# A change to a kernel

A Trainium2 kernel in Tile. Each change is traced through the code before it is run; then its result is given, and at the end why.

## The inputs

From the reference program:

~~~python
D_MODEL = 1024
BATCH = 1
SEQ = 256
DEPTH = 2
HEAD_DIM = 64
ATTN_WIDTH = D_MODEL
N_Q_HEADS = ATTN_WIDTH // HEAD_DIM
N_KV_HEADS = N_Q_HEADS // 4
Q_PER_KV = N_Q_HEADS // N_KV_HEADS
KV_WIDTH = N_KV_HEADS * HEAD_DIM
WINDOW = 128
ATTN_BLOCK = 128
D_INNER = D_MODEL
SSM_HEAD_DIM = 64
N_SSM_HEADS = D_INNER // SSM_HEAD_DIM
N_SSM_GROUPS = 2
SSM_HEADS_PER_GROUP = N_SSM_HEADS // N_SSM_GROUPS
D_STATE = 128
CONV_WIDTH = 4
CHUNK = 128
CONV_CH = D_INNER + 2 * N_SSM_GROUPS * D_STATE
MIX_WIDTH = ATTN_WIDTH + D_INNER
IN_SPLITS = tuple(int(s) for s in np.cumsum([ATTN_WIDTH, KV_WIDTH, KV_WIDTH, ATTN_WIDTH, D_INNER, CONV_CH]))
IN_WIDTH = IN_SPLITS[-1] + N_SSM_HEADS
DEEPNORM_ALPHA = (2.0 * DEPTH) ** 0.25
DEEPNORM_BETA = (8.0 * DEPTH) ** -0.25
LN_EPS = 1e-5
RMS_EPS = 1e-5
DEPTH_2 = 1
GRID_W = 64
EPS = 1e-6
D_CONV = 1024
CONV_WIDTH_2 = 3
N_HEADS = 8
N_KV_HEADS_2 = 2
HEAD_DIM_2 = 128
AXIS_DIM = HEAD_DIM_2 // 2
ROPE_THETA = 10000.0
Q_BLOCK = 128
def setup_inputs(seed=0):
    out = dict(first_inputs(seed))
    for name, value in second_inputs(seed + 1).items():
        if name != "x":
            out[name + "_2"] = value
    for name, value in third_inputs(seed + 2).items():
        if name != "x":
            out[name + "_3"] = value
    return out
def setup_inputs(seed=0):
    import zlib
    import numpy as np
    out = dict(_drawn_inputs(seed))
    spreads = {}
    factors = {'conv_b': 3.544,
     'ssm_norm_w': 3.882,
     'sinks': 4.005,
     'q_norm_g_2': 8.0,
     'k_norm_g_2': 8.0,
     'b_ada_3': 7.264,
     'norm_w_3': 7.271,
     'q_lora_norm_w_3': 8.0,
     'kv_lora_norm_w_3': 8.0,
     'w_uq_3': 3.139,
     'qn_nope_a_3': 8.0,
     'qn_rope_a_3': 8.0,
     'kn_nope_a_3': 8.0,
     'kn_rope_a_3': 8.0,
     'qn_b_3': 8.0,
     'kn_b_3': 8.0}
    for name, (base, spread) in spreads.items():
        noise = np.random.default_rng([zlib.crc32(name.encode()), seed]).standard_normal(out[name].shape)
        drawn = base * np.exp(spread * noise) if base else spread * noise
        out[name] = __import__('jax').numpy.asarray(drawn.astype(out[name].dtype))
    for name, factor in factors.items():
        out[name] = (out[name] * factor).astype(out[name].dtype)
    return out
~~~

## The kernel

This version passes the check below. Parts that the changes do not touch are left out, as marked.

~~~python
import math
from contextlib import ExitStack
from itertools import chain, cycle, islice, zip_longest
import numpy as np
import concourse.bass as bass
import concourse.tile as tile
from concourse import mybir
F32 = mybir.dt.float32
F32R = mybir.dt.float32r
I32 = mybir.dt.int32
AF = mybir.ActivationFunctionType
ALU = mybir.AluOpType
AX = mybir.AxisListType.X
PSUM = bass.MemoryType.PSUM
P = 128
T = 256
D = 1024
NT = T // P
NK = D // P
ALPHA = 4.0 ** 0.25
NEG = 1.0e30
GR = 2048
# ... lines 23 to 31 left out
PERM_ROPE = np.concatenate([np.arange(0, 128, 2), np.arange(1, 128, 2)])
class Packer:
    def __init__(self):
        self.parts, self.off, self.kt, self.at = [], {}, {}, 0
    def add(self, name, w, nkt, ncols):
        k, n = w.shape
        self.kt[name] = k // P
        w = w.reshape(k // P, P, n)
        out = []
        for c0 in range(0, n, ncols):
            c1 = min(n, c0 + ncols)
            for k0 in range(0, k // P, nkt):
                k1 = min(k // P, k0 + nkt)
                g = np.ascontiguousarray(w[k0:k1, :, c0:c1].transpose(1, 0, 2)).reshape(-1)
                out.append((self.at, k0, k1 - k0, c0, c1 - c0))
                self.parts.append(g)
                self.at += g.size
        self.off[name] = out
    def array(self):
        return np.concatenate(self.parts)
class Cols:
    def __init__(self):
        self.parts, self.off, self.n = [], {}, 0
    def add(self, name, v):
        v = np.asarray(v)
        a = v.reshape(-1, P).T
        self.off[name] = (self.n, a.shape[1])
        self.parts.append(a)
        self.n += a.shape[1]
    def array(self):
        return np.ascontiguousarray(np.concatenate(self.parts, axis=1))
class Rows:
    def __init__(self):
        self.parts, self.off, self.n = [], {}, 0
    def add(self, name, v):
        v = np.asarray(v).reshape(-1)
        self.off[name] = (self.n, v.size)
        self.parts.append(v)
        self.n += v.size
    def array(self):
        return np.ascontiguousarray(np.concatenate(self.parts or [np.zeros(1, np.float32)]))[None, :]
def consts():
    f = np.float32
    i = np.arange(P)
    c = Cols()
    c.parts.append(np.eye(P, dtype=f)); c.off["ident"] = (c.n, P); c.n += P
    c.parts.append((i[:, None] <= i[None, :]).astype(f)); c.off["U"] = (c.n, P); c.n += P
    c.parts.append((i[:, None] < i[None, :]).astype(f)); c.off["Us"] = (c.n, P); c.n += P
    c.parts.append(np.ones((P, P), f)); c.off["ones"] = (c.n, P); c.n += P
    d0 = (i[:, None] - i[None, :]).astype(f)
    j = np.arange(2 * P)
# ... lines 83 to 89 stand in the diff
    pass
def pack_block1(L, a):
    f = lambda n: np.asarray(a[n])
    w_in, w_out = f("w_in"), f("w_out")
    for l in range(2):
        w = w_in[l]
        q, k, v, za, zs, xbc, dt = np.split(w, np.cumsum([1024, 256, 256, 1024, 1024, 1536]), axis=1)
        L.pk.add(f"q{l}", q[:, PERM_ATTN], 8, 256)
        L.pk.add(f"k{l}", k, 8, 256)
        L.pk.add(f"v{l}", np.concatenate([v, dt], axis=1), 3, 272)
        L.pk.add(f"bc{l}", xbc[:, 1024:], 8, 256)
        L.pk.add(f"xs{l}", xbc[:, :1024], 8, 256)
        L.pk.add(f"za{l}", za[:, PERM_ATTN], 8, 256)
        L.pk.add(f"zs{l}", zs, 8, 256)
        wo = np.concatenate([w_out[l][1024:], w_out[l][:1024][PERM_ATTN]], axis=0)
# ... lines 105 to 113 left out
        L.rows.add(f"dtb{l}", f("dt_bias")[l])
        L.rows.add(f"alog{l}", f("a_log")[l])
        L.rows.add(f"sinks{l}", f("sinks")[l])
    L.big["lngb"] = np.ascontiguousarray(np.stack([f("ln_g"), f("ln_b")], axis=1)).reshape(2, 2 * D)
def pack_block2(L, a):
    f = lambda n: np.asarray(a[n + "_2"])[0]
    w = f("w_in")
    cb, cc, cx, q, k, v, gc, ga = np.split(w, np.cumsum([1024, 1024, 1024, 1024, 256, 256, 1024]), axis=1)
    hp = lambda m: m.reshape(m.shape[0], -1, P)[:, :, PERM_ROPE].reshape(m.shape[0], -1)
    L.pk.add("mq", hp(q), 8, 256)
    L.pk.add("mkv", np.concatenate([hp(k), v], axis=1), 4, 512)
    for i in range(4):
        s = slice(256 * i, 256 * i + 256)
# ... lines 127 to 138 left out
    L.cols.add("qng", f("q_norm_g")[PERM_ROPE])
    L.cols.add("kng", f("k_norm_g")[PERM_ROPE])
    i = np.arange(64)
    rot = np.zeros((P, P), np.float32)
    rot[i + 64, i] = -1.0
    rot[i, i + 64] = 1.0
    t = np.arange(T)
    inv = np.float32(10000.0) ** (-np.arange(0, 64, 2, dtype=np.float32) / np.float32(64))
    ang = np.concatenate([(t // 64).astype(np.float32)[:, None] * inv, (t % 64).astype(np.float32)[:, None] * inv],
                         axis=1).T
    tab = np.concatenate([rot, np.tile(np.cos(ang), (2, 1)), np.tile(np.sin(ang), (2, 1))], axis=1)
    L.big["rope2"] = np.ascontiguousarray(tab.astype(np.float32))
# ... lines 151 to 157 stand in the diff
    wm[:, 16:] = w2.reshape(16, 8, P, GR)
    L.big["wm"] = wm
def pack_block3(L, a):
    f = lambda n: np.asarray(a[n + "_3"])
    w = f("w_in")[0]
    cq, ckv, kr, ga, qb, kb, vb, fb, gb, ma, mb = np.split(
        w, np.cumsum([384, 256, 32, 512, 512, 512, 512, 8, 512, 1024]), axis=1)
    L.pk.add("ada", f("w_ada")[0], 4, 512)
    L.pk.add("kvf", np.concatenate([kr, fb, kb, vb], axis=1), 4, 356)
    L.pk.add("lora", np.concatenate([cq, ckv], axis=1), 8, 256)
    L.pk.add("ga3", ga, 8, 256)
    L.pk.add("qb", qb, 8, 256)
# ... lines 170 to 177 left out
    one = np.ones(64, np.float32)
# ... lines 179 to 186 left out
    L.rows.add("bf", f("b_f")[0])
    L.rows.add("qnr", f("qn_rope_a")[0])
    L.rows.add("knr", f("kn_rope_a")[0])
    L.big["bada"] = np.ascontiguousarray(f("b_ada")[0].reshape(6, 512))
    L.big["posn"] = np.ascontiguousarray(f("positions")[0].reshape(NT, P).T)
    i = np.arange(P)
    j = np.arange(2 * P)
    z = np.float32(0)
    q = np.concatenate([np.where(i[None, :] // 64 <= i[:, None] // 64, z, np.float32(-NEG)),
                        np.where(j[None, :] // 64 <= (i[:, None] + P) // 64, z, np.float32(-NEG)),
                        np.where(i[None, :] <= i[:, None], z, np.float32(NEG)),
                        np.where(j[None, :] <= i[:, None] + P, z, np.float32(NEG))], axis=1)
    L.big["mask3"] = np.ascontiguousarray(q.astype(np.float32))
    sel = np.zeros((P, P), np.float32)
    sel[[0, 1, 32, 64, 96]] = 1.0
# ... lines 202 to 204 left out
    inv = np.float32(10000.0) ** (-np.arange(0, 32, 2, dtype=np.float32) / np.float32(32))
    L.big["ada_c"] = np.ascontiguousarray(np.concatenate([sel, half, np.tile(inv, (P, 1))], axis=1).astype(np.float32))
class Net:
    def __init__(self, tc, L, ap, ctx, tags, raw_bufs=4, half_bufs=3, ahead=2):
        self.tc, self.nc, self.L, self.ap = tc, tc.nc, L, ap
        self.const = ctx.enter_context(tc.tile_pool(name="const", bufs=1))
# ... lines 211 to 213 left out
        self.rings = {n: cycle([f"{n}{i}" for i in range(m)]) for n, m in (("raw", raw_bufs), ("half", half_bufs))}
        self.stream = "n"
# ... lines 216 to 218 left out
        self.moe_stream([], ["raw"])
        nc = self.nc
        n = L.cst.n
        self.cst = self.const.tile([P, n], F32, name="cst")
        self.colt = self.const.tile([P, L.cols.n], F32, name="colt")
        nr = max(1, L.rows.n)
        self.rowt = self.const.tile([P, nr], F32, name="rowt")
        self.ident = self.c("ident")
        self.ones = self.c("ones")
    def consts(self):
# ... lines 229 to 231 left out
        nc.sync.dma_start(self.rowt, ap["rows"].to_broadcast([P, self.rowt.shape[1]]))
    def cut(self, t, shape):
        n = int(np.prod(shape[1:]))
        t = t[:, :n]
        if len(shape) == 3:
            t = t.rearrange("p (a b) -> p a b", a=shape[1])
# ... lines 238 to 240 left out
    def sm(self, shape, name, dt=F32):
        n = int(np.prod(shape[1:]))
        for size, bufs in ((16, 12), (64, 10 if self.stream == "s" else 4), (160, 1)):
            if n <= size:
                return self.cut(self.act.tile([P, size], dt, name=name, tag=f"{self.stream}{size}", bufs=bufs), shape)
        raise ValueError(shape)
    def tl(self, tag, shape, name, dt=F32):
        size, bufs = self.tags[tag]
        return self.cut(self.act.tile([P, size], dt, name=name, tag=tag, bufs=bufs), shape)
    def a8(self, name, tag, dt=F32):
        return self.slot(tag, name, dt)
    def c(self, name):
        o, n = self.L.cst.off[name]
        return self.cst[:, o:o + n]
# ... lines 255 to 262 left out
    def aux(self, name="aux"):
        return self.ps.tile([P, 512], F32, name=name, tag="aux", bufs=3)
    def po(self, name="o"):
        return self.ps.tile([P, 512], F32, name=name, tag="o", bufs=2)
    def slot(self, tag, name, dt=F32):
# ... lines 268 to 270 left out
    def raw(self, off, n):
        t = self.slot("raw", "raw")
        src = bass.AP(tensor=self.ap["wd"].tensor, offset=self.ap["wd"].offset + off, ap=[[n, P], [1, n]])
        self.nc.sync.dma_start(t[:, :n], src)
        return t
    def plan(self, names):
        self.todo = self.halves(names)
        self.order = []
    def halves(self, names):
        nc = self.nc
        for name in names:
            extra = list(self.extra.get(name, ()))
            left = self.count(name)
            for off, k0, nk, c0, ncol in self.L.pk.off[name]:
                t = self.raw(off, nk * ncol)
                step = GR // 2 // ncol
                for s0 in range(0, nk, step):
# ... lines 288 to 292 left out
                    src = t[:, s0 * ncol:s1 * ncol]
# ... lines 294 to 297 left out
    def prepare(self, n):
        for _ in range(n):
            nxt = next(self.todo, None)
            if nxt is not None:
                self.order.append(nxt)
# ... lines 303 to 336 left out
    def dense_t(self, name, x, nkt, evict, head=0, tail=0, done=None, side=iter(())):
        ps = {}
        parts = []
        total = self.count(name)
        for i, part in enumerate(self.weights(name)):
# ... lines 342 to 352 left out
            parts = []
    def rows_part(self, parts, tiles, x, nkt, evict, ps):
        nc = self.nc
        for k0, nk, c0, ncol, wh, wl in parts:
            step = min(512, ncol)
            for kk in range(nk):
                kt = k0 + kk
                xh, xl = x(kt)
                for t in tiles:
                    ts = slice(t * P, t * P + P)
                    for j in range(0, ncol, step):
# ... lines 364 to 369 left out
                        first, last = kt == 0, kt == nkt - 1
                        nc.tensor.matmul(o, xh[:, ts], wh[:, kk, js], start=first, stop=False, skip_group_check=True)
                        nc.tensor.matmul(o, xh[:, ts], wl[:, kk, js], start=False, stop=False, skip_group_check=True)
                        nc.tensor.matmul(o, xl[:, ts], wh[:, kk, js], start=False, stop=last, skip_group_check=True)
                        if last:
# ... lines 375 to 378 left out
    def lag(self, n):
        work, now = [], [0]
        def push(f):
            work.append((now[0] + n, f))
# ... lines 383 to 397 left out
    def rstd(self, v, shape, name):
        V = self.nc.vector
        y = self.sm(shape, name + "y")
        t = self.sm(shape, name + "t")
        V.tensor_scalar(t.bitcast(I32), v.bitcast(I32), 1, None, op0=ALU.logical_shift_right)
        V.tensor_scalar(y.bitcast(I32), t.bitcast(I32), -1.0, float(0x5F3759DF), op0=ALU.mult, op1=ALU.add)
        for _ in range(3):
            V.tensor_tensor(t, y, y, op=ALU.mult)
            V.scalar_tensor_tensor(t, t, -0.5, v, op0=ALU.mult, op1=ALU.mult)
            V.scalar_tensor_tensor(y, t, 1.5, y, op0=ALU.add, op1=ALU.mult)
        return y
    def log1p_exp_neg(self, e, shape, name):
        nc = self.nc
        w = self.sm(shape, name + "w")
        l = self.sm(shape, name + "ln")
        d = self.sm(shape, name + "d")
        r = self.sm(shape, name + "rc")
        nc.vector.tensor_scalar(w, e, 1.0, None, op0=ALU.add)
        nc.scalar.activation(l, w, AF.Ln)
        nc.vector.scalar_tensor_tensor(d, w, -1.0, e, op0=ALU.add, op1=ALU.subtract)
        nc.vector.reciprocal(r, w)
        nc.vector.tensor_tensor(d, d, r, op=ALU.mult)
        nc.vector.tensor_tensor(l, l, d, op=ALU.subtract)
        return l
    def cols_of(self, rows, evict):
        for k in range(0, NK, 4):
            pv = self.aux().rearrange("p (j q) -> p j q", j=4)
            for j in range(4):
                self.nc.tensor.transpose(pv[:, j], rows[:, (k + j) * P:(k + j + 1) * P], self.ident)
            evict(pv, k)
    def x_tile(self, rows, t, x, gain, bias=None):
        nc, V = self.nc, self.nc.vector
        xh, xl = x
        ts = slice(t * P, t * P + P)
        def ev(pv, k):
            y = None if bias is None else self.tl("ev", [P, 4, P], "xy")
            for j in range(4):
                f = k + j
                g = gain[:, f:f + 1]
                if bias is None:
                    nc.scalar.activation(xh[:, f, ts], pv[:, j], AF.Copy, scale=g)
                    V.scalar_tensor_tensor(xl[:, f, ts], pv[:, j], g, xh[:, f, ts].bitcast(F32), op0=ALU.mult,
                                           op1=ALU.subtract)
                else:
                    V.tensor_scalar(y[:, j], pv[:, j], g, bias[:, f:f + 1], op0=ALU.mult, op1=ALU.add)
            if bias is not None:
                self.split(xh[:, k:k + 4, ts], xl[:, k:k + 4, ts], y)
        self.cols_of(rows, ev)
    def new_x(self):
        return self.kt(self.a8("xh", "X", F32R)), self.kt(self.a8("xl", "Y", F32R))
    def rms_tile(self, rows, u):
        nc, V = self.nc, self.nc.vector
# ... lines 450 to 456 stand in the diff
    def silu2(self, dst, src, z):
        self.nc.scalar.activation(src, z, AF.Tanh, scale=0.5)
        self.nc.vector.scalar_tensor_tensor(dst, src, 1.0, z, op0=ALU.add, op1=ALU.mult)
    def layer1(self, l, h, x, pre, nxt):
        nc = self.nc
        V = nc.vector
        col, row = self.col, self.row
        S2 = [P, 2, T]
        xk = lambda kt: (x[0][:, kt], x[1][:, kt])
        vt = self.tl("vt", S2, "vt")
        dtr = self.sm([P, NT, 16], "dtr")
        def ev_v(ps, t, c0, n):
            nc.scalar.activation(vt[:, t], ps[:, 0:256], AF.Copy)
# ... lines 470 to 472 left out
        xsT = self.kt(self.a8("xsT", "A2"))
        bcT = self.tl("bcT", [P, 4, T], "bcT")
        cw, cb = self.cwh
        def conv(ps, f0, dst):
            u = self.tl("ev", [P, 2, T + 3], "cvin")
            V.memset(u[:, :, 0:3], 0.0)
            nc.scalar.activation(u[:, :, 3:], ps, AF.Copy)
            acc = self.tl("ev", S2, "cvacc")
# ... lines 481 to 486 left out
            th = self.tl("ev", S2, "cvth")
            nc.scalar.activation(th, acc, AF.Tanh)
            V.scalar_tensor_tensor(dst, th, 1.0, acc, op0=ALU.add, op1=ALU.mult)
        self.dense_f(f"bc{l}", x, lambda ps, m: conv(ps, 8 + m, bcT[:, m:m + 2]))
        M4 = [self.a8("M", slot).rearrange("p (q c j l) -> p q c j l", q=2, c=NT, j=4) for slot in ("A4", "A5")]
        Cs = self.a8("Cs", "A1").rearrange("p (q j l) -> p q j l", q=4, j=4)
        scan = chain(self.ssd_decays(steps[1], bcT, M4, Cs), self.ssd(l, steps, M4, Cs, xsT, bcT))
        self.dense_f(f"xs{l}", x, lambda ps, m: conv(ps, m, xsT[:, m:m + 2]), scan, 2)
        qT = self.kt(self.a8("qT", "A0"))
        kT = self.tl("kT", S2, "kT")
        self.dense_f(f"k{l}", x, lambda ps, m: nc.scalar.activation(kT, ps, AF.Copy), scan)
        self.dense_f(f"q{l}", x, lambda ps, m: nc.scalar.activation(qT[:, m:m + 2], ps, AF.Copy), scan)
        self.drain(scan)
        oT = self.kt(self.a8("oT", "A1"))
        attn = self.attention1(l, qT, kT, vt, oT)
        zs, za = self.kt(self.a8("zs", "A4")), self.kt(self.a8("za", "A5"))
        sh, sl = self.kt(self.a8("sh", "A3", F32R)), self.kt(self.a8("sl", "A6", F32R))
        self.dense_f(f"zs{l}", x, lambda ps, m: self.silu2(zs[:, m:m + 2], self.tl("ev", S2, "zth"), ps), attn)
# ... lines 505 to 507 left out
        self.dense_f(f"za{l}", x, lambda ps, m: self.silu2(za[:, m:m + 2], self.tl("ev", S2, "zth"), ps), norm)
        self.drain(norm)
        ah, al = self.kt(self.a8("ah", "A0", F32R)), self.kt(self.a8("al", "A4", F32R))
# ... lines 511 to 516 left out
        def done(t):
            self.stream = "n"
            st = self.sm([P, 2, 6], "bnst")
            mv = self.sm([P, 2], "bnmv")
            ve = self.sm([P, 1], "bnve")
            for j in range(2):
                V.bn_stats(st[:, j], h[:, t, j * 512:(j + 1) * 512])
            V.bn_aggr(mv, st)
            V.tensor_scalar(ve, mv[:, 1:2], 1e-5, None, op0=ALU.add)
            rs = self.rstd(ve, [P, 1], "ln")
            V.tensor_scalar(h[:, t], h[:, t], mv[:, 0:1], rs, op0=ALU.subtract, op1=ALU.mult)
            nxt(t)
        pre()
        self.dense_t(f"wo{l}", xo, 16, ev_o, tail=self.half_bufs + len(self.extra.get(f"wo{l}", ())), done=done)
    def attention1(self, l, qT, kT, vt, oT):
        nc, V = self.nc, self.nc.vector
        dist = self.c("dist")
        sink = self.row(f"sinks{l}")
        self.stream = "a"
        sink8 = self.sm([P, 16], "sink8")
        V.tensor_scalar(sink8, sink, 8.0, None, op0=ALU.mult)
        KS = ((0, slice(0, 128)), (1, slice(128, 384)))
        S, inv = {}, {}
        def scores(gp):
            s = S[gp] = [self.tl("s4", [P, 4, 384], "s4") for p in range(2)]
            for i in range(4):
                pp = [self.aux(), self.aux()]
# ... lines 544 to 554 left out
        def softmax(gp):
            s = S[gp]
            inv[gp] = self.sm([P, 2, 4, 2], "inv")
            for p in range(2):
                kv = 2 * gp + p
                self.stream = "a"
                mx = self.sm([P, 4, 2], "mx")
                nb = self.sm([P, 4, 2], "nb")
                es = self.sm([P, 4, 2], "es")
# ... lines 564 to 572 left out
                for i in range(4):
                    for b, ks in KS:
                        nc.scalar.activation(s[p][:, i, ks], s[p][:, i, ks], AF.Exp, bias=nb[:, i, b:b + 1], scale=0.125,
                                             accum_out=sm[:, i, b:b + 1])
# ... lines 577 to 612 left out
        nc, V = self.nc, self.nc.vector
        row = self.row
        self.stream = "s"
# ... lines 616 to 620 left out
        V.scalar_tensor_tensor(dt, dtr, 0.0, lp, op0=ALU.max, op1=ALU.add)
# ... lines 622 to 635 left out
        nc, V = self.nc, self.nc.vector
# ... lines 637 to 664 left out
        nc, V = self.nc, self.nc.vector
# ... lines 666 to 708 left out
    def gated_norm(self, l, g, z2, sh, sl):
        nc, V = self.nc, self.nc.vector
        pr = self.mm("pr")
        prv = pr.rearrange("p (g t) -> p g t", g=2)
        for gg in range(2):
# ... lines 714 to 727 left out
            rs = self.rstd(ve, [P, 2], "gn")
# ... lines 729 to 738 left out
        nc, V = self.nc, self.nc.vector
# ... lines 740 to 771 left out
    def mixer(self, h, x, done):
        nc, V = self.nc, self.nc.vector
# ... lines 774 to 793 left out
        self.stream = "s"
# ... lines 795 to 809 left out
        nc.scalar.activation(k1, pkv, AF.Copy, scale=col("kng"))
# ... lines 811 to 829 left out
        self.stream = "s"
# ... lines 831 to 834 left out
        ah, al = self.kt(self.a8("ah", "A3", F32R)), self.kt(self.a8("al", "A4", F32R))
        side = self.attention2(qT, kT, vt, sc, ah, al)
        ch, cl = self.kt(self.a8("ch", "A5", F32R)), self.kt(self.a8("cl", "A6", F32R))
        for i in range(4):
            m0 = 2 * i
            cc = self.tl("ev", S2, "ccs")
            u = self.tl("ev", [P, 2, T + 2], "cvu")
            acc = self.tl("ev", S2, "cva")
            def ev_cc(ps, m):
                nc.scalar.activation(cc, ps, AF.Copy)
# ... lines 845 to 861 left out
        gc, ga = self.kt(self.a8("gc", "A0")), self.kt(self.a8("ga", "A1"))
        self.dense_f("mgc", x, lambda ps, m: nc.scalar.activation(gc[:, m:m + 2], ps, AF.Tanh, scale=0.5))
        self.dense_f("mga", x, lambda ps, m: nc.scalar.activation(ga[:, m:m + 2], ps, AF.Tanh, scale=0.5))
        mh, ml = self.kt(self.a8("mh", "A2", F32R)), self.kt(self.a8("ml", "X", F32R))
        self.dense_f("mco", (ch, cl), lambda ps, m: V.scalar_tensor_tensor(gc[:, m:m + 2], gc[:, m:m + 2], 1.0, ps,
                                                                           op0=ALU.add, op1=ALU.mult))
        self.fetch(2)
        def ev_ao(ps, m):
            ms = slice(m, m + 2)
            V.scalar_tensor_tensor(ga[:, ms], ga[:, ms], 1.0, ps, op0=ALU.add, op1=ALU.mult)
            V.tensor_tensor(gc[:, ms], gc[:, ms], ga[:, ms], op=ALU.add)
            nc.scalar.activation(mh[:, ms], gc[:, ms], AF.Copy, scale=0.5)
            V.scalar_tensor_tensor(ml[:, ms], gc[:, ms], 0.5, mh[:, ms].bitcast(F32), op0=ALU.mult, op1=ALU.subtract)
        self.dense_f("mao", (ah, al), ev_ao)
        self.fetch(4)
        self.dense_t("mo", lambda kt: (mh[:, kt], ml[:, kt]), NK,
                     lambda ps, t, c0, n: V.tensor_tensor(h[:, t, c0:c0 + n], h[:, t, c0:c0 + n], ps, op=ALU.add),
                     tail=self.half_bufs, done=done)
    def attention2(self, qT, kT, vt, sc, ah, al):
        nc, V = self.nc, self.nc.vector
        for kv in range(2):
            pr = self.a8("pr", ("A1", "A2")[kv]).rearrange("p (h t k) -> p h t k", h=4, t=NT)
            self.stream = "a"
            mx = self.sm([P, 4, 2], "mx")
            sm = self.sm([P, 4, 2], "sm")
            for i in range(4):
                hd = 4 * kv + i
                pv = self.aux().rearrange("p (t k) -> p t k", t=NT)
                for t in range(NT):
                    nc.tensor.matmul(pv[:, t], qT[:, hd, t * P:t * P + P], kT[:, kv], start=True, stop=True)
                V.tensor_reduce(mx[:, i], pv, axis=AX, op=ALU.max)
                V.scalar_tensor_tensor(mx[:, i], mx[:, i], -1.0, sc.rearrange("p (t h) -> p h t", t=NT)[:, hd],
                                       op0=ALU.mult, op1=ALU.mult)
                for t in range(NT):
                    nc.scalar.activation(pr[:, i, t], pv[:, t], AF.Exp, bias=mx[:, i, t:t + 1],
                                         scale=sc[:, 8 * t + hd:8 * t + hd + 1], accum_out=sm[:, i, t:t + 1])
                yield
            V.reciprocal(sm, sm)
# ... lines 900 to 902 left out
            yield
            for t in range(NT):
                o = self.po("o0")
                for b in range(NT):
                    ps = self.aux()
                    for i in range(4):
                        nc.tensor.transpose(ps[:, i * P:(i + 1) * P], pr[:, i, t, b * P:(b + 1) * P], self.ident)
                    pt = self.tl("at", [P, 512], "pt")
                    nc.scalar.activation(pt, ps, AF.Copy)
                    nc.tensor.matmul(o, vt[:, b, kv * P:kv * P + P], pt, start=b == 0, stop=b == 1)
                    yield
                ov = o.rearrange("p (i q) -> p i q", i=4)
# ... lines 915 to 937 stand in the diff
            for j in range(4):
# ... lines 939 to 1007 stand in the diff
        W = self.tl("ev", [P, NT, 4, 32], "W")
        s3 = [P, 4, 32]
        for t in range(NT):
            V.tensor_tensor(S[:, t], self.c("iota")[:, None, :].to_broadcast(s3), pos4[:, t, :, None].to_broadcast(s3),
                            op=ALU.is_equal)
            V.tensor_tensor(W[:, t], S[:, t], w4[:, t, :, None].to_broadcast(s3), op=ALU.mult)
        Sv = S.rearrange("p t e s -> p t (e s)")
        Wv = W.rearrange("p t e s -> p t (e s)")
        xg = self.tl("b4", [P, NK, P], "xg")
        for k in range(0, NK, 4):
            ps = self.aux()
            for j in range(4):
# ... lines 1020 to 1022 left out
            for j in range(4):
                nc.scalar.activation(xg[:, k + j], ps[:, j * P:(j + 1) * P], AF.Copy,
                                     scale=self.col("n2g")[:, k + j:k + j + 1])
        pw = self.aux()
        for t in range(NT):
            nc.tensor.transpose(pw[:, t * P:(t + 1) * P], Wv[:, t], self.ident)
        wt = self.tl("ev", [P, T], "wt")
        V.tensor_copy(wt, pw[:, :T])
        p1, p3 = self.mm("p1"), self.mm("p3")
        for k in range(NK):
            for w, ps in ((0, p1), (1, p3)):
                raw = [x.rearrange("p (e f) -> p e f", e=2) for x in load(2 * k + w)]
                for e in range(4):
                    es = slice(32 * e, 32 * e + 32)
                    nc.tensor.matmul(ps[es], xg[:, k, es], raw[e // 2][:, e % 2], start=k == 0, stop=k == NK - 1, tile_position=(0, 32 * e))
        hs = self.tl("at", [P, 512], "hs")
        nc.scalar.activation(hs, p1, AF.Silu)
        V.tensor_tensor(hs, hs, p3, op=ALU.mult)
        ph = self.aux()
        for f in range(4):
# ... lines 1043 to 1069 stand in the diff
    def fetch(self, n):
        for _ in range(n):
            g, j = divmod(len(self.wm), 24)
# ... lines 1073 to 1081 stand in the diff
                if 24 * g + j == 383:
                    last()
                return self.wm[24 * g + j]
            return f
        for g in range(16):
# ... lines 1087 to 1097 stand in the diff
        V.tensor_copy(ni, n)
        rounds = nc.values_load(ni[0:1, 0:1], min_val=0, max_val=7)
        pos2 = self.const.tile([P, NT, 64], F32, name="pos2")
        V.tensor_scalar(pos2, pos, -32.0, None, op0=ALU.add)
        with tc.For_i(0, rounds, 1):
            with tc.For_i(0, 16, 1) as g:
                def load(j):
                    src = self.ap["wm"][bass.ds(g, 1), j].rearrange("o p n -> (o p) n")
                    t = [self.tl("s4", [P, GR // 2], "wm") for _ in range(2)]
                    for i in range(2):
                        nc.sync.dma_start(t[i], src[:, i * (GR // 2):(i + 1) * (GR // 2)])
                    return t
                es = bass.ds(g * 4, 4)
                p4 = self.sm([P, NT, 4], "p4")
                w4 = self.sm([P, NT, 4], "w4")
                V.tensor_copy(p4, pos2[:, :, es])
                V.tensor_copy(w4, Wt[:, :, es])
                self.moe_group(u, p4, w4, load, h, "b4")
            V.tensor_scalar(pos2, pos2, -32.0, None, op0=ALU.add)
    def ada(self):
        nc, V = self.nc, self.nc.vector
        ac = self.const.tile([P, P + 2 + 16], F32, name="ada_c")
        nc.gpsimd.dma_start(ac, self.ap["ada_c"])
        sel, self.half, self.inv3 = ac[:, 0:P], ac[:, P:P + 2], ac[:, P + 2:P + 18]
        cT = self.col("c3")
        adac = self.const.tile([P, 16], F32, name="adac")
        self.gate3 = self.const.tile([P, D], F32, name="gate3")
        self.shift3 = adac[:, 0:8]
        self.wsc3 = self.const.tile([P, 8], F32, name="wsc3")
        for n in range(6):
            ps = self.mm()
            for k0 in range(2):
                off, _, nk, _, ncol = self.L.pk.off["ada"][2 * n + k0]
                raw = self.raw(off, GR).rearrange("p (k c) -> p k c", k=4)
                yield
                for j in range(4):
                    nc.tensor.matmul(ps[32 * j:32 * j + 32], cT[:, 4 * k0 + j:4 * k0 + j + 1].to_broadcast([P, 32]), raw[:, j],
                                     start=k0 == 0, stop=k0 == 1, tile_position=(0, 32 * j))
                yield
            part = self.tl("ev", [P, 512], "part")
# ... lines 1138 to 1140 left out
            pb = self.aux()
            if n < 4:
                for j in range(4):
                    nc.tensor.matmul(pb[:, j:j + 1], part[:, j * P:(j + 1) * P], sel[:, 0:1], start=True, stop=True)
                V.tensor_copy(adac[:, 4 * n:4 * n + 4], pb[:, 0:4])
            else:
                nc.tensor.matmul(pb, sel, part, start=True, stop=True)
                V.tensor_copy(self.gate3[:, (n - 4) * 512:(n - 3) * 512], pb)
        V.scalar_tensor_tensor(self.wsc3, adac[:, 8:16], 1.0, self.col("nw3"), op0=ALU.add, op1=ALU.mult)
    def tables3(self):
        nc, V = self.nc, self.nc.vector
        self.stream = "s"
# ... lines 1153 to 1160 left out
        parts, rest = [], 2.0 * math.pi
        for b in (5, 13, 21, 29, 37):
            p_ = math.floor(rest * 2.0 ** b) / 2.0 ** b
            parts.append(p_)
            rest -= p_
        big = 1.5 * 2.0 ** 23
        self.cs3 = self.const.tile([P, NT, 32], F32, name="cos3")
        self.sn3 = self.const.tile([P, NT, 32], F32, name="sin3")
        for quarter, dst in ((0.25, self.cs3), (0.0, self.sn3)):
# ... lines 1170 to 1175 left out
            for p_ in parts:
# ... lines 1177 to 1184 left out
    def head_rstd(self, x, sq, n, name):
        nc, V = self.nc, self.nc.vector
        a, b = x.shape[1], x.shape[2]
        nc.scalar.activation(sq, x, AF.Square)
        ss = self.sm([P, a, b], name + "ss")
        V.tensor_reduce(ss, sq, axis=AX, op=ALU.add)
        V.tensor_scalar(ss, ss, 1.0 / n, 1e-6, op0=ALU.mult, op1=ALU.add)
        return self.rstd(ss, [P, a, b], name)
    def rotate3(self, dst, x, tmp, heads):
        V = self.nc.vector
        sh, s2 = [P, NT, heads, 32], [P, NT, heads, 16]
# ... lines 1196 to 1198 left out
        V.tensor_tensor(x, x, cs.to_broadcast(sh), op=ALU.mult)
# ... lines 1200 to 1204 left out
    def attend3(self, kind, qT, kT, v, gate2, yh, yl, mask, qsc=None, cum=None):
        nc, V = self.nc, self.nc.vector
# ... lines 1207 to 1209 left out
        def scores(hp):
            S[hp] = []
            pp = [self.aux(), self.aux()]
# ... lines 1213 to 1217 left out
            for p in range(2):
# ... lines 1219 to 1221 left out
                mx = self.sm([P, 2], "mx3")
# ... lines 1223 to 1238 left out
                for b, ks in KS:
                    nc.scalar.activation(s[:, ks], s[:, ks], AF.Exp, bias=mx[:, b:b + 1], scale=scale,
                                         accum_out=sm[:, b:b + 1])
# ... lines 1242 to 1269 left out
    def block3(self, h, x, out):
        nc, V = self.nc, self.nc.vector
# ... lines 1272 to 1314 left out
        self.stream = "n"
        pn = self.aux("pn")
# ... lines 1317 to 1374 left out
    def fox_start(self, krf, kb, kbT, pq):
        nc, V = self.nc, self.nc.vector
        self.stream = "s"
# ... lines 1378 to 1384 left out
        V.scalar_tensor_tensor(lf, lf, 0.0, lp, op0=ALU.min, op1=ALU.subtract)
# ... lines 1386 to 1388 left out
        self.stream = "s"
# ... lines 1390 to 1399 left out
        for m in range(0, 4, 2):
            pv = self.aux().rearrange("p (m t) -> p m t", m=2)
# ... lines 1402 to 1404 left out
            nc.scalar.activation(kbT[:, m:m + 2], pv, AF.Copy, scale=self.col("knb"))
            yield
        self.stream = "s"
# ... lines 1408 to 1410 left out
        V.tensor_scalar(qsc, self.rstd(qv, [P, 16], "qbr"), 0.125, None, op0=ALU.mult)
        self.fox = qsc, cum
        yield
    def mla_start(self, qa, ka, krf, qaT, kaT):
        nc, V = self.nc, self.nc.vector
        row, col = self.row, self.col
        sqk = self.a8("sq3", "A2")[:, :1536].rearrange("p (t h d) -> p t h d", t=NT, h=8)
        rt = self.tl("at", [P, NT, 8, 32], "rt")
        s32 = [P, NT, 8, 32]
        for xa, wh in ((qa, "q"), (ka, "k")):
            self.stream = "s"
            ns = self.head_rstd(xa[:, :, :, 0:64], sqk[:, :, :, 0:64], 64, wh + "ns")
            V.tensor_tensor(xa[:, :, :, 0:64], xa[:, :, :, 0:64], ns[:, :, :, None].to_broadcast([P, NT, 8, 64]), op=ALU.mult)
            yield
        self.stream = "s"
        xr = qa[:, :, :, 64:96]
        rs = self.head_rstd(xr, sqk[:, :, :, 64:96], 32, "qrs")
        V.tensor_tensor(xr, xr, rs[:, :, :, None].to_broadcast(s32), op=ALU.mult)
        V.tensor_tensor(xr, xr, row("qnr")[:, None, None, :].to_broadcast(s32), op=ALU.mult)
        self.rotate3(xr, xr, rt, 8)
        yield
        self.stream = "s"
        k1 = krf[:, :, 0:32].rearrange("p t (o d) -> p t o d", o=1)
        rs = self.head_rstd(k1, rt[:, :, 0:1], 32, "krs")
        V.tensor_tensor(k1, k1, rs[:, :, :, None].to_broadcast([P, NT, 1, 32]), op=ALU.mult)
        V.tensor_tensor(k1, k1, row("knr")[:, None, None, :].to_broadcast([P, NT, 1, 32]), op=ALU.mult)
        self.rotate3(ka[:, :, :, 64:96], k1, rt[:, :, 0:1], 1)
        yield
        for xa, dst, g in ((qa, qaT, "q96"), (ka, kaT, "k96")):
            for hd in range(0, 8, 2):
                pv = self.aux().rearrange("p (m t) -> p m t", m=2)
# ... lines 1442 to 1444 left out
                nc.scalar.activation(dst[:96, hd:hd + 2], pv[:96], AF.Copy, scale=col(g)[:96])
                if hd % 4:
                    yield
def make_layout(a, blocks=(1, 2, 3)):
    L = Layout()
    L.pk, L.cols, L.rows, L.cst, L.big = Packer(), Cols(), Rows(), consts(), {}
    if 1 in blocks:
        x = np.asarray(a["x"])[0]
        L.big["xT"] = np.ascontiguousarray(x.T.reshape(NK, P, T).transpose(1, 0, 2))
        L.big["x"] = np.ascontiguousarray(x.reshape(NT, P, D).transpose(1, 0, 2))
# ... lines 1455 to 1459 left out
    arrays = {"wd": L.pk.array(), "cols": L.cols.array(), "rows": L.rows.array(), "cst": L.cst.array(), **L.big}
    return L, arrays
TAGS = dict(kT=(512, 1), vt=(512, 1), bcT=(1024, 1), ev=(520, 6), at=(512, 6), b4=(1024, 2), s4=(1536, 2))
# ... lines 1463 to 1465 left out
DENSE3 = (["kvf", "qb", "lora", "gb3", "ga3", "uq", "ukv", "mb3", "ma3", "brb", "bra", "out3"])
EARLY = ["A5", "A6", "A4", "A3", "A1", "A0", "half", "half", "half", "A2", "X", "raw", "raw", "raw", "raw"]
def build(tc, L, ap, out):
    with ExitStack() as ctx:
        net = Net(tc, L, ap, ctx, TAGS)
        net.extra = EXTRA
        h = net.const.tile([P, NT, D], F32, name="hres")
        net.plan(DENSE)
        x = net.block1(h)
        net.back = net.ada()
        u8 = []
        def to_route(t):
            if t == 0:
# ... lines 1479 to 1499 stand in the diff
    from concourse.bass_utils import run_bass_kernel_spmd
    L, arrays = make_layout(inputs)
    nc = bacc.Bacc("TRN2", target_bir_lowering=False, num_devices=1)
    ap, feed = {}, {}
    for n, v in arrays.items():
        feed[f"in_{n}_dram"] = v
        ap[n] = nc.dram_tensor(f"in_{n}_dram", v.shape, mybir.dt.from_np(v.dtype), kind="ExternalInput").ap()
    out = nc.dram_tensor("out_0_dram", (P, NT, D), F32, kind="ExternalOutput").ap()
    with tile.TileContext(nc) as tc:
        build(tc, L, ap, out)
    r = run_bass_kernel_spmd(nc, [feed], core_ids=[0])
    y = np.asarray(r.results[0]["out_0_dram"])
    return np.ascontiguousarray(y.transpose(1, 0, 2)).reshape(1, T, D)
~~~

## The check

Each version is built for the chip and then run in the instruction-level simulator with its race detector on. The run must end, and the outputs must be finite and agree with the reference within bounds. A version can fail by a data race, a semaphore race, a deadlock, NaN or inf, wrong values, a read of memory that it has not written, or a refusal by the build. The simulator fills memory that was never written with NaN and refuses most reads of bytes that still belong to an earlier tile. Tile gives a tile its slot at its first write; tiles of one tag take their slots in the order in which the code first writes them, while other ready work may be reordered; a deadlock over slots is found when the kernel is built.

## Change 1, to the kernel above

~~~diff
--- before.py
+++ after.py
@@ -83,7 +83,8 @@
     d1 = (i[:, None] - j[None, :] + P).astype(f)
     dm = np.concatenate([d0, d1], axis=1)
     dm = np.where((dm >= 0) & (dm < P), dm, f(NEG)).astype(f)
-    c.parts.append(np.tile(np.arange(32, dtype=f), (P, 1))); c.off["iota"] = (c.n, 32); c.n += 32
+    c.parts.append(np.tile(np.arange(1, 33, dtype=f), (P, 1))); c.off["iota"] = (c.n, 32); c.n += 32
+    c.parts.append(np.tile(np.arange(8, 0, -1, dtype=f), (P, 1))); c.off["down"] = (c.n, 8); c.n += 8
     c.parts.append(dm); c.off["dist"] = (c.n, 384); c.n += 384
     return c
 class Layout:
@@ -151,7 +152,7 @@
     wr = np.concatenate([f("w_group"), f("w_router")], axis=1)
     L.big["wr"] = np.ascontiguousarray(wr.reshape(NK, P, 72).transpose(1, 0, 2))
     w1, w3 = (f(n).reshape(16, 4, 8, P, 512).transpose(0, 2, 3, 1, 4) for n in ("w1", "w3"))
-    w2 = f("w2").reshape(16, 2, 2, 4, P, D).transpose(0, 3, 1, 4, 2, 5)
+    w2 = f("w2").reshape(16, 4, 4, P, 2, 512).transpose(0, 4, 2, 3, 1, 5)
     wm = np.empty((16, 24, P, GR), np.float32)
     wm[:, 0:16:2] = w1.reshape(16, 8, P, GR)
     wm[:, 1:16:2] = w3.reshape(16, 8, P, GR)
@@ -450,7 +451,21 @@
         ss = self.sm([P, 1], "rmss")
         nc.scalar.activation(u, rows, AF.Square, accum_out=ss)
         V.tensor_scalar(ss, ss, 1.0 / D, 1e-6, op0=ALU.mult, op1=ALU.add)
-        V.tensor_scalar(u, rows, self.rstd(ss, [P, 1], "rms"), None, op0=ALU.mult)
+        rs = self.rstd(ss, [P, 1], "rms")
+        V.tensor_scalar(u, rows, rs, None, op0=ALU.mult)
+        return rs
+    def rms_half(self, rows, u, n, ss):
+        nc, V = self.nc, self.nc.vector
+        self.stream = "n"
+        ns = slice(512 * n, 512 * n + 512)
+        s = self.sm([P, 1], "rmss")
+        nc.scalar.activation(u[:, ns], rows[:, ns], AF.Square, accum_out=s)
+        if n == 0:
+            V.tensor_scalar(s, s, 1.0 / D, 1e-6, op0=ALU.mult, op1=ALU.add)
+            ss.append(s)
+        else:
+            V.scalar_tensor_tensor(s, s, 1.0 / D, ss[0], op0=ALU.mult, op1=ALU.add)
+            V.tensor_scalar(u, rows, self.rstd(s, [P, 1], "rms"), None, op0=ALU.mult)
     def split(self, hi, lo, src, eng=None):
         self.nc.scalar.activation(hi, src, AF.Copy)
         (eng or self.nc.vector).tensor_tensor(lo, src, hi.bitcast(F32), op=ALU.subtract)
@@ -915,23 +930,20 @@
                 hs, ts = slice(4 * kv, 4 * kv + 4), slice(t * P, t * P + P)
                 nc.scalar.activation(ah[:, hs, ts], ov, AF.Copy)
                 V.tensor_tensor(al[:, hs, ts], ov, ah[:, hs, ts].bitcast(F32), op=ALU.subtract)
-    def first_max(self, x, mx, shape, name):
+    def first_max(self, x, mx, name):
         V = self.nc.vector
-        n = shape[2]
-        iota = self.c("iota")[:, None, :n].to_broadcast(shape)
-        c = self.sm(shape, name + "c")
-        i = self.sm(shape[:2], name + "i")
-        V.tensor_tensor(c, x, mx[:, :, None].to_broadcast(shape), op=ALU.is_lt)
-        V.scalar_tensor_tensor(c, c, 64.0, iota, op0=ALU.mult, op1=ALU.add)
-        V.tensor_reduce(i, c, axis=AX, op=ALU.min)
-        V.tensor_tensor(c, iota, i[:, :, None].to_broadcast(shape), op=ALU.is_equal)
+        c = self.sm([P, 8], name + "c")
+        i = self.sm([P, 1], name + "i")
+        V.scalar_tensor_tensor(c, x, mx, self.c("down"), op0=ALU.is_ge, op1=ALU.mult)
+        V.tensor_reduce(i, c, axis=AX, op=ALU.max)
+        V.tensor_scalar(c, c, i, None, op0=ALU.is_equal)
         return c
     def route_start(self):
         wr = self.tl("bcT", [P, NK, 72], "wr")
         self.nc.gpsimd.dma_start(wr, self.ap["wr"])
-        return wr, self.tl("at", [P, NT, 72], "lg")
-    def route_tile(self, u, t, wr, lg):
-        nc = self.nc
+        return wr, self.tl("at", [P, NT, 64], "A"), self.const.tile([P, NT, 64], F32, name="Wt")
+    def route_tile(self, rows, rs, t, wr, A, Wt):
+        nc, V = self.nc, self.nc.vector
         pl = self.aux("pl")
         def ev(pv, k):
             y = self.tl("ev", [P, 4, P], "uT")
@@ -939,69 +951,63 @@
                 f = k + j
                 nc.scalar.activation(y[:, j], pv[:, j], AF.Copy, scale=self.col("n2g")[:, f:f + 1])
                 nc.tensor.matmul(pl[:, :72], y[:, j], wr[:, f], start=f == 0, stop=f == NK - 1)
-        self.cols_of(u, ev)
-        nc.vector.tensor_copy(lg[:, t], pl[:, :72])
-    def route(self, lg):
-        nc, V = self.nc, self.nc.vector
+        self.cols_of(rows, ev)
         self.stream = "s"
-        s8 = [P, NT, 8]
-        b8 = lambda x: x[:, :, None].to_broadcast(s8)
-        gl = lg[:, :, 0:8]
-        gm = self.sm([P, NT], "gm")
+        lg = self.tl("at", [P, 72], "lg")
+        V.tensor_scalar(lg, pl[:, :72], rs, None, op0=ALU.mult)
+        s8 = [P, 8]
+        gl = lg[:, 0:8]
+        gm = self.sm([P, 1], "gm")
         V.tensor_reduce(gm, gl, axis=AX, op=ALU.max)
-        og = self.first_max(gl, gm, s8, "og")
-        ge = self.sm(s8, "ge")
-        pg = self.sm([P, NT], "pg")
-        V.tensor_tensor(ge, gl, b8(gm), op=ALU.subtract)
-        nc.scalar.activation(ge, ge, AF.Exp)
-        V.tensor_reduce(pg, ge, axis=AX, op=ALU.add)
-        V.reciprocal(pg, pg)
-        e4 = self.sm([P, NT, 8, 8], "e4")
+        og = self.first_max(gl, gm, "og")
+        e4 = self.tl("at", [P, 8, 8], "e4")
         sel = self.sm(s8, "sel")
-        for t in range(NT):
-            V.tensor_tensor(e4[:, t], lg[:, t, 8:72].rearrange("p (g e) -> p g e", g=8),
-                            og[:, t, :, None].to_broadcast([P, 8, 8]), op=ALU.mult)
-            V.tensor_reduce(sel[:, t], e4[:, t].rearrange("p g e -> p e g"), axis=AX, op=ALU.add)
-        v1 = self.sm([P, NT], "v1")
-        v2 = self.sm([P, NT], "v2")
+        V.tensor_tensor(e4, lg[:, 8:72].rearrange("p (g e) -> p g e", g=8), og[:, :, None].to_broadcast([P, 8, 8]), op=ALU.mult)
+        V.tensor_reduce(sel, e4.rearrange("p g e -> p e g"), axis=AX, op=ALU.add)
+        v1 = self.sm([P, 1], "v1")
+        v2 = self.sm([P, 1], "v2")
         V.tensor_reduce(v1, sel, axis=AX, op=ALU.max)
-        o1 = self.first_max(sel, v1, s8, "o1")
+        o1 = self.first_max(sel, v1, "o1")
         s2 = self.sm(s8, "s2")
         V.scalar_tensor_tensor(s2, o1, -NEG, sel, op0=ALU.mult, op1=ALU.add)
         V.tensor_reduce(v2, s2, axis=AX, op=ALU.max)
-        o2 = self.first_max(s2, v2, s8, "o2")
-        w2 = self.sm([P, NT], "w2")
-        w1 = self.sm([P, NT], "w1")
+        o2 = self.first_max(s2, v2, "o2")
+        a8 = self.sm(s8, "a8s")
+        V.tensor_tensor(a8, o1, o2, op=ALU.add)
+        place = lambda dst, src: V.tensor_tensor(dst[:, t].rearrange("p (g e) -> p g e", g=8),
+                                                 og[:, :, None].to_broadcast([P, 8, 8]),
+                                                 src[:, None, :].to_broadcast([P, 8, 8]), op=ALU.mult)
+        place(A, a8)
+        ge = self.sm(s8, "ge")
+        pg = self.sm([P, 1], "pg")
+        V.tensor_scalar(ge, gl, gm, None, op0=ALU.subtract)
+        nc.scalar.activation(ge, ge, AF.Exp, accum_out=pg)
+        V.reciprocal(pg, pg)
+        w2 = self.sm([P, 1], "w2")
+        w1 = self.sm([P, 1], "w1")
         V.tensor_tensor(w2, v2, v1, op=ALU.subtract)
         nc.scalar.activation(w2, w2, AF.Exp)
         V.tensor_scalar(w1, w2, 1.0, None, op0=ALU.add)
         V.reciprocal(w1, w1)
         V.tensor_tensor(w1, w1, pg, op=ALU.mult)
         V.tensor_tensor(w2, w2, w1, op=ALU.mult)
-        a8 = self.sm(s8, "a8s")
-        V.tensor_tensor(a8, o1, o2, op=ALU.add)
-        V.tensor_tensor(o1, o1, b8(w1), op=ALU.mult)
-        V.tensor_tensor(o2, o2, b8(w2), op=ALU.mult)
-        V.tensor_tensor(o1, o1, o2, op=ALU.add)
-        A = self.tl("at", [P, NT, 64], "A")
-        Wt = self.const.tile([P, NT, 64], F32, name="Wt")
-        for t in range(NT):
-            for dst, src in ((A, a8), (Wt, o1)):
-                V.tensor_tensor(dst[:, t].rearrange("p (g e) -> p g e", g=8),
-                                og[:, t, :, None].to_broadcast([P, 8, 8]),
-                                src[:, t, None, :].to_broadcast([P, 8, 8]), op=ALU.mult)
+        V.tensor_scalar(o1, o1, w1, None, op0=ALU.mult)
+        V.scalar_tensor_tensor(o1, o2, w2, o1, op0=ALU.mult, op1=ALU.add)
+        place(Wt, o1)
+    def route(self, A):
+        nc, V = self.nc, self.nc.vector
         pp = self.aux("pp")
         nc.tensor.matmul(pp[:, 0:64], self.c("Us"), A[:, 0], start=True, stop=True)
-        nc.tensor.matmul(pp[:, 64:128], self.c("Us"), A[:, 1], start=True, stop=False)
-        nc.tensor.matmul(pp[:, 64:128], self.ones, A[:, 0], start=False, stop=True)
-        nc.tensor.matmul(pp[:, 128:192], self.ones, A[:, 0], start=True, stop=False)
-        nc.tensor.matmul(pp[:, 128:192], self.ones, A[:, 1], start=False, stop=True)
+        nc.tensor.matmul(pp[:, 64:128], self.ones, A[:, 0], start=True, stop=False)
+        nc.tensor.matmul(pp[:, 64:128], self.c("Us"), A[:, 1], start=False, stop=True)
         pos = self.const.tile([P, NT, 64], F32, name="pos")
         V.scalar_tensor_tensor(pos, pp[:, 0:128].rearrange("p (t e) -> p t e", t=NT), 1.0, A, op0=ALU.add, op1=ALU.mult)
-        V.tensor_scalar(pos, pos, -1.0, None, op0=ALU.add)
-        cnt = self.sm([P, 1], "cnt")
-        V.tensor_reduce(cnt, pp[:, 128:192], axis=AX, op=ALU.max)
-        return pos, Wt, cnt
+        pn = self.aux("pn")
+        nc.tensor.matmul(pn[:, 0:64], self.ones, A[:, 0], start=True, stop=False)
+        nc.tensor.matmul(pn[:, 0:64], self.ones, A[:, 1], start=False, stop=True)
+        cnt = self.const.tile([P, 1], F32, name="cnt")
+        V.tensor_reduce(cnt, pn[:, 0:64], axis=AX, op=ALU.max)
+        return pos, cnt
     def moe_group(self, u, pos4, w4, load, h, ytag="s4", done=None):
         nc, V = self.nc, self.nc.vector
         S = self.tl("ev", [P, NT, 4, 32], "S")
@@ -1043,27 +1049,23 @@
             nc.tensor.transpose(ph[:, f * P:(f + 1) * P], hs[:, f * P:(f + 1) * P], self.ident)
         hT = self.tl("at", [P, 4, P], "hT")
         V.tensor_copy(hT, ph.rearrange("p (f s) -> p f s", f=4))
-        py = [self.po("py0"), self.po("py1")]
-        for f in range(4):
-            for q in range(2):
-                raw = load(16 + 2 * f + q)
-                for j in range(2):
-                    e = 2 * q + j
-                    es = slice(32 * e, 32 * e + 32)
-                    for n in range(2):
-                        nc.tensor.matmul(py[n][es], hT[:, f, es], raw[j][:, n * 512:(n + 1) * 512], start=f == 0,
-                                         stop=f == 3, tile_position=(0, 32 * e))
         y = self.tl(ytag, [P, D], "y")
         for n in range(2):
-            nc.scalar.activation(y[:, n * 512:(n + 1) * 512], py[n], AF.Copy)
-        for t in range(NT):
-            for n in range(2):
+            py = self.po("py")
+            ns = slice(n * 512, (n + 1) * 512)
+            for f in range(4):
+                raw = [x.rearrange("p (e c) -> p e c", e=2) for x in load(16 + 4 * n + f)]
+                for e in range(4):
+                    es = slice(32 * e, 32 * e + 32)
+                    nc.tensor.matmul(py[es], hT[:, f, es], raw[e // 2][:, e % 2], start=f == 0, stop=f == 3,
+                                     tile_position=(0, 32 * e))
+            nc.scalar.activation(y[:, ns], py, AF.Copy)
+            for t in range(NT):
                 ps = self.aux()
-                ns = slice(n * 512, (n + 1) * 512)
                 nc.tensor.matmul(ps, wt[:, t * P:(t + 1) * P], y[:, ns], start=True, stop=True)
                 V.tensor_tensor(h[:, t, ns], h[:, t, ns], ps, op=ALU.add)
-            if done:
-                done(t)
+                if done:
+                    done(t, n)
     def moe_stream(self, early, ring):
         self.wm_slots = chain(early, cycle(ring))
         self.wm = []
@@ -1073,9 +1075,8 @@
             t = self.slot(next(self.wm_slots), "wm")
             self.nc.sync.dma_start(t, self.ap["wm"][g, j])
             self.wm.append((t[:, :GR // 2], t[:, GR // 2:]))
-    def moe_block(self, h, u, lg, done, last=lambda: None):
-        pos, Wt, cnt = self.route(lg)
-        self.moe_rest(u, pos, Wt, cnt, h)
+    def moe_block(self, h, u, A, Wt, last, done):
+        pos, cnt = self.route(A)
         def load(g):
             def f(j):
                 self.fetch(24 * g + j + 1 - len(self.wm))
@@ -1087,11 +1088,13 @@
             es = slice(4 * g, 4 * g + 4)
             self.stream = "n"
             self.moe_group(u, pos[:, :, es], Wt[:, :, es], load(g), h, done=done if g == 15 else None)
+            if g == 0:
+                self.fetch(2)
+                self.moe_rest(u, pos, Wt, cnt, h)
     def moe_rest(self, u, pos, Wt, cnt, h):
         nc, V, tc = self.nc, self.nc.vector, self.tc
         th = self.sm([P, 8], "th")
-        V.tensor_scalar(th, self.c("iota")[:, 0:8], 32.0, 32.0, op0=ALU.mult, op1=ALU.add)
-        V.tensor_scalar(th, th, cnt, None, op0=ALU.is_lt)
+        V.tensor_scalar(th, self.c("iota")[:, 0:8], 32.0, cnt, op0=ALU.mult, op1=ALU.is_lt)
         n = self.sm([P, 1], "nr")
         V.tensor_reduce(n, th, axis=AX, op=ALU.add)
         ni = self.const.tile([P, 1], I32, name="ni")
@@ -1479,21 +1482,22 @@
                 u = net.a8("un", "Y")
                 u8.extend([u[:, :D], u[:, D:]])
                 u8.extend(net.route_start())
-            net.rms_tile(h[:, t], u8[t])
-            net.route_tile(u8[t], t, *u8[2:])
+            net.route_tile(h[:, t], net.rms_tile(h[:, t], u8[t]), t, *u8[2:])
         net.moe_stream(EARLY, EARLY)
         net.mixer(h, x, to_route)
         net.drain(net.back)
-        net.fetch(len(EARLY) - 6 - 4)
+        net.fetch(len(EARLY) - 6)
         net.tables3()
-        x3 = []
-        def to_x3(t):
-            if t == 0:
-                x3.extend(net.new_x())
-            u = net.tl("s4", [P, D], "un")
-            net.rms_tile(h[:, t], u)
-            net.x_tile(u, t, x3, net.wsc3, net.shift3)
-        net.moe_block(h, u8[:2], u8[3], to_x3, lambda: net.plan(DENSE3) or net.prepare(3))
+        x3, un, ss = [], [], [[], []]
+        def to_x3(t, n):
+            if n == 0:
+                if t == 0:
+                    x3.extend(net.new_x())
+                un.append(net.tl("s4", [P, D], "un"))
+            net.rms_half(h[:, t], un[t], n, ss[t])
+            if n == 1:
+                net.x_tile(un[t], t, x3, net.wsc3, net.shift3)
+        net.moe_block(h, u8[:2], *u8[3:], lambda: net.plan(DENSE3) or net.prepare(3), to_x3)
         net.block3(h, x3, out)
 def kernel(**inputs):
     import concourse.bacc as bacc
~~~

### Trace

1. Hunks in order.
- consts: `iota` becomes 1..32; new `down` 8..1.
- `w2` repack for `wm` granules 16..23.
- `rms_tile` returns `rs`; new `rms_half` (ring n16).
- `first_max` per tile; `route_start` returns `wr`, `A` (tag at), `Wt` (const).
- `route_tile` holds the routing (s16, at, aux); `route` keeps `pos` and `cnt` (aux `pp`, `pn`).
- `moe_group`: `py` per half n (tag o); `done(t, n)`.
- `moe_block`: `moe_rest` moves behind group 0, after `fetch(2)`.
- `moe_rest`: fused `th`.
- build: `fetch(9)` for `fetch(5)`; `to_x3(t, n)` (s4, X, Y).

2. Slot numbering. `pos = (count + 1) * A` is now 1-based, 0 where unselected. `iota` is 1..32, so 0 matches nothing. `pos2 = pos - 32` sends slot 33 to 1; slot 32 and unselected entries go to 0 or below. `th` is `32*iota < cnt` with thresholds 32..256: cnt 32 gives 0 rounds, 33 gives 1, 256 gives 7, inside `max_val=7`. The numbering is consistent.

3. `w2` layout. Axes are (g, e, f, p, n, c); `transpose(0,4,2,3,1,5)` gives (g, n, f, p, e, c). The granule is 16+4n+f, as in `load(16 + 4 * n + f)`. Free layout is e*512+c, so the halves hold e 0,1 and e 2,3, matching `raw[e // 2][:, e % 2]`. Each e writes its own quadrant with `start=f == 0`. The Trainium skill, "PSUM — Partial Sum Buffer", states that groups in different quadrants of one bank are independent.

4. `first_max`. `c = (x >= mx) * down` peaks at the first maximal index, and `i >= 1`, so `is_equal` yields one-hot. All operands are SBUF from partition 0. Logits `(h*g)@wr * rs` equal the old ones up to rounding. `tensor_scalar(lg, pl[:, :72], rs)` has one PSUM tensor input and one pointer scalar, which is legal.

5. PSUM groups in `pp`. Columns 0:64 open and close first. The `start=True` on 64:128 clears bits, not data, and the `Us` matmul then adds. `pn` is a separate tile with one group. Both are correct.

6. Ring s16, 12 slots: does a write wait for a slot that only a later instruction frees? Tiles per call, in order: 1 gm, 2 ogc, 3 ogi, 4 sel, 5 v1, 6 o1c, 7 o1i, 8 s2, 9 v2, 10 o2c, 11 o2i, 12 a8s, 13 ge, 14 pg, 15 w2, 16 w1. Slots come from a free pool at first write. At `ge` the dead tiles are ogi, sel, o1i, s2, o2i and a8s, and `gm` dies with that write. Live: gm, og, v1, o1, v2, o2, ge, then pg, w2, w1, a peak of about 9 of 12. `sc` of attention2 may be an s16 tile (allocation left out), but its readers finish before `mo`. Tile 1's writes follow tile 0's in tag order, so tile 0 always progresses. No cycle exists under free-pool allocation.

7. Ring at, 6 slots. `A` is first written at `place(A, a8)` in t=0, after `lg` and `e4`; it lives to the `pos` instruction. The peak is A, lg, e4. `A[:, 1]` and `Wt[:, 1]` are written at t=1, before `route` and `moe_group` read them. `rs` (n16) is read in the same call. `cnt` now lives past group 0 and sits in const, so no ring reuses it.

8. `wm` slots. `EARLY` has 15 entries. Fetches are 2+4+9 = 15 before the MoE. `fetch(9)` takes the remaining three "half", then A2, X and four "raw". The last four must wait for `mo` to release raw, A2 (`mh`) and X (`ml`); `ada` is drained before this line. Group 0's `load(j)` fetches up to j, with granule 15 reusing A5 after granule 0 is consumed. Consumption runs j = 0..23 in order, so each reuse waits on an earlier matmul only. `slot` (268-270) and part of `f` (1081) are left out.

9. The dynamic loop after group 0. `fetch(2)` loads granules 24 and 25 into positions 24 mod 15 = 9 (A2) and 10 (X). Their previous holders, granules 9 and 10, are consumed in group 0. They stay live across the loop and are read in group 1. The old code held 11 granules live across the same loop, so no new kind of lifetime arises. If `f` prefetches further, it is not visible. The loop body uses s4 (two `wm` halves), b4 (`xg`, `y`), ev, at, aux, o and mm. Group 0's `y` sits in s4 and is dead after its `wt` matmuls, before the loop. `self.stream` is now "n": `th`, `nr`, `p4`, `w4` use n16, each written before it is read.

10. s4 inside the loop, 2 slots. Each `load` takes both slots; the matmuls read both and release them. With n=0 done, `load(20)` waits only on the matmuls of granule 19. `y` in b4 is written at n=0 while `xg` is dead. The additions into `h` commute, so running the extra rounds after group 0 leaves the sum the same up to rounding.

11. Group 15 and `to_x3`: s4 has two slots; is a third needed? Order: `y` (s4) is first written at n=0. `done(0,0)` writes `un[0][:, 0:512]`, taking the second slot. `done(1,0)` allocates `un[1]` in s4 and `rms_half` writes `u[:, ns]` with `nc.scalar.activation(... Square ...)`. That is a third live tile. `y` is released only after the n=1, t=1 matmul. `un[0]` is released after `x_tile` in `done(0,1)`.

12. Can the later work pass the stalled write? Tile may reorder other ready work. The n=1 matmuls into `py`, the copy into `y[:, 512:]` and the `h` updates do not depend on `un[1]`. Tags o and aux are unaffected. The n16 tag is the question. The stalled Square also first-writes `s` ("rmss", n16) through `accum_out`. `done(0,1)` allocates its own `s` in n16 later in code order, and tiles of one tag are first written in code order. So `un[0]` cannot be freed before the stalled instruction.

13. The other exit is `y`. Its last readers are `matmul(ps, wt[:, t*P:...], y[:, ns])` at n=1, t=0 and t=1, each with a new aux tile `ps`. Aux order: `ps(0,1)`, then the two `cols_of` tiles of `x_tile(un[0])`, then `ps(1,1)`. Those transposes need `un[0]` normalised, which needs the n16 tile `s` of `done(0,1)`, which follows the stalled `s`. The chain: Square on `un[1]` waits for an s4 slot; `y` waits for `ps(1,1)`; `ps(1,1)` waits for the `x_tile` aux writes; those wait for `s(0,1)`; `s(0,1)` waits for `s(1,0)`, written by the stalled Square. The cycle closes. In the old code `un` of t=1 came after every reader of `y`, so two slots were enough. `TAGS` still has `s4=(1536, 2)` and `ytag` defaults to "s4".

14. Remaining places. `rms_half` arithmetic is s1/D + (s0/D + 1e-6), which is right. `new_x` takes X and Y after granules and `u` are released, with no cycle through `x3`.

15. Weighing. Indexing, packing and PSUM flags close cleanly. The s4 cycle of steps 11 to 13 rests on printed lines and the tag-order rule, and holds on every schedule. It is expected to be found at build as a slot deadlock, before any run.

Verdict before the run: it deadlocks (chance of passing: 10 in 100).

### Result

The version deadlocked.

~~~text
DeadlockException: Deadlock detected!
Tile un_11126 (needed by I-11128, InstActivation from kernel.py::462) is waiting for a slot of tag 's4' of pool 'act' (bufs=2); all of that tag's slots are held by un_11119, y_11087.
Tile whl_11264 (needed by I-11265, InstActivation from kernel.py::295) is waiting for a slot of tag 'half0' of pool 'act' (bufs=1); all of that tag's slots are held by whl_11153.
Tile whl_11269 (needed by I-11270, InstActivation from kernel.py::295) is waiting for a slot of tag 'half1' of pool 'act' (bufs=1); all of that tag's slots are held by whl_11156.
Tile whl_11272 (needed by I-11273, InstActivation from kernel.py::295) is waiting for a slot of tag 'half2' of pool 'act' (bufs=1); all of that tag's slots are held by whl_11161.
Tile raw_11399 (needed by I-11400, InstDMACopy from kernel.py::275) is waiting for a slot of tag 'raw3' of pool 'act' (bufs=1); all of that tag's slots are held by raw_11159.
Tile raw_11433 (needed by I-11434, InstDMACopy from kernel.py::275) is waiting for a slot of tag 'raw0' of pool 'act' (bufs=1); all of that tag's slots are held by raw_11267.
Tile raw_11470 (needed by I-11471, InstDMACopy from kernel.py::275) is waiting for a slot of tag 'raw1' of pool 'act' (bufs=1); all of that tag's slots are held by raw_11329.
Tile raw_11530 (needed by I-11531, InstDMACopy from kernel.py::275) is waiting for a slot of tag 'raw2' of pool 'act' (bufs=1); all of that tag's slots are held by raw_11363.
If the tiles on a line above must be live at the same time, raise bufs= for their tag or give some of them another tag.
  line 1512, in kernel: with tile.TileContext(nc) as tc:
~~~

## Trying a fix

Steps 11 to 13 found this fault. In the message, un_11126 is `un[1]`, refused by s4 (bufs=2), whose holders un_11119 and y_11087 are `un[0]` and group 15's `y`. The repair must move `y` off s4; b4 already takes it in the dynamic loop, without added space.

~~~diff
--- before.py
+++ after.py
@@ -1088,5 +1088,6 @@
             es = slice(4 * g, 4 * g + 4)
             self.stream = "n"
-            self.moe_group(u, pos[:, :, es], Wt[:, :, es], load(g), h, done=done if g == 15 else None)
+            self.moe_group(u, pos[:, :, es], Wt[:, :, es], load(g), h, "b4" if g == 15 else "s4",
+                           done=done if g == 15 else None)
             if g == 0:
                 self.fetch(2)
~~~

Group 15's `y` fits b4's 1024 columns beside `xg`, so both slots of s4 serve `un[0]` and `un[1]`, and the n16 and aux orders no longer close a cycle. SBUF does not grow. Later b4 tiles of block3, likely among the left-out lines, wait only for `y` to be read. The remaining risk is a second fault hidden by the deadlock: block3 was not fully scheduled, and no value was yet computed or compared. Chance of passing: 85 in 100.

The patched version passed the check.

The pass confirms that two s4 slots serve `un[0]` and `un[1]` once group 15's `y` is in b4; it does not show how near the unpatched order was to other limits, nor was the patched version run on a chip. The patch cures the fault for the check, adds no slot and keeps the whole change. Its cost is that later b4 tiles may wait for `y`; that block3 has such tiles was a guess at left-out lines. The try's "must move `y` off s4" is too strong: the message also allows a larger `bufs` for s4, or another tag for `un`.

## Why change 1 failed

The rule that decides the case is that of the message's closing advice: tiles that must be live together need as many slots as there are tiles. The check adds that tiles of one tag are first written in code order, which closes both ways out.

In the earlier kernel `done(t)` came after both halves of `y` for that t and consumed its `un` within the call. The `un` of t=1 followed every reader of `y`, so two slots were enough.

On a chip. The build stops while the instructions are being ordered, so no program exists and nothing reaches a chip.

The trace in hindsight. Steps 11 to 13 decided it and hold, apart from one remark in step 12: it calls aux unaffected, while step 13 itself runs the cycle through aux. Steps 8 and 9 are false in treating part of `f` as left out: line 1081 stands in the diff as `self.fetch(24 * g + j + 1 - len(self.wm))`, which fetches only up to granule `24 * g + j`. Step 8 also miscounts at "The last four": A2, X and four "raw" are six entries. Step 7 is false at "it lives to the `pos` instruction": the two `pn` matmuls read `A` after it. Its "`rs` (n16)" has no printed support, since `rms_tile` sets no `self.stream` and `route_tile` leaves it at "s". Step 6 is false at "about 9 of 12": `gm` dies at the write of `ge`, `ge` at that of `pg`, and `v1` and `v2` at that of `w2`, so the peak of the listed tiles is 7. Steps 6 and 8 rested on left-out lines; the patched version keeps that code and its pass settles those doubts for the check.

To carry over. When a callback moves inside a loop so that a tile is written in one trip and finished in a later one, count the tiles of that tag live at once, including the caller's own tile, against the tag's `bufs`. Where the count exceeds `bufs`, check whether the work that would free a slot must follow the stalled instruction, through its result or through the first-write order of any tag.
